# A change to a kernel

A Trainium2 kernel in raw Bass. Each change is traced through the code before it is run; then its result is given, and at the end why.

## The inputs

From the reference program:

~~~python
D_MODEL = 1024
BATCH = 1
SEQ = 256
DEPTH = 2
GRID_W = 64
CTX_LEN = 256
N_SUB = 3
D_FF = 2816
NA_HEADS = 8
NA_HEAD_DIM = 64
NA_KH = 8
NA_KW = 16
ML_HEADS = 4
ML_HEAD_DIM = 128
ML_CHUNK = 128
ROPE_THETA = 10000.0
SG_CHUNK = 128
SG_WIDTH = 2048
SG_GROUPS = 8
NA_WIDTH = NA_HEADS * NA_HEAD_DIM
ML_WIDTH = ML_HEADS * ML_HEAD_DIM
MIX_WIDTH = NA_WIDTH + ML_WIDTH
N_GATES = 4 * ML_HEADS
P_EVEN = 3 * NA_WIDTH + 4 * ML_WIDTH + N_GATES
SPLITS = (NA_WIDTH, 2 * NA_WIDTH, 3 * NA_WIDTH, 3 * NA_WIDTH + ML_WIDTH, 3 * NA_WIDTH + 2 * ML_WIDTH,
          3 * NA_WIDTH + 3 * ML_WIDTH, 3 * NA_WIDTH + 4 * ML_WIDTH)
N_EVEN = (DEPTH + 1) // 2
N_ODD = DEPTH // 2
EPS = 1e-6
HEAD_DIM = 64
BLOCK = 128
A_HEADS = 8
A_KV_HEADS = 2
WINDOW = 128
B_HEADS = 8
FOX_BIAS_INIT = 3.0
C_HEADS = 8
IDX_HEADS = 4
IDX_DIM = 64
DSA_TOPK_MAX = 256
D_HEADS = 8
MLA_Q_RANK = 256
MLA_KV_RANK = 128
MLA_NOPE = 64
MLA_ROPE = 32
MLA_V = 64
N_EXPERTS = 16
N_GROUPS = 4
TOPK_GROUPS = 1
def setup_inputs(seed=0):
    out = dict(first_inputs(seed))
    for name, value in second_inputs(seed + 1).items():
        if name != "x":
            out[name + "_2"] = value
    return out
def setup_inputs(seed=0):
    import zlib
    import numpy as np
    out = dict(_drawn_inputs(seed))
    spreads = {}
    factors = {'na_rpb': 8.0,
     'ml_head_g': 4.599,
     'sg_ln_g': 4.643,
     'sg_ln_b': 8.0,
     'even_b_f_2': 64.0,
     'even_sinks_2': 5.742,
     'odd_q_norm_2': 8.0,
     'odd_kv_norm_2': 8.0}
    for name, (base, spread) in spreads.items():
        noise = np.random.default_rng([zlib.crc32(name.encode()), seed]).standard_normal(out[name].shape)
        drawn = base * np.exp(spread * noise) if base else spread * noise
        out[name] = jnp.asarray(drawn.astype(out[name].dtype))
    for name, factor in factors.items():
        out[name] = (out[name] * factor).astype(out[name].dtype)
    return out
~~~

## The kernel

This version passes the check below. Parts that the changes do not touch are left out, as marked.

~~~python
from contextlib import ExitStack, nullcontext
import numpy as np
import concourse.bass as bass
from concourse import mybir
F32 = mybir.dt.float32
F32R = mybir.dt.float32r
I32 = mybir.dt.int32
ALU = mybir.AluOpType
ACT = mybir.ActivationFunctionType
AX = mybir.AxisListType
P = 128
D = 1024
KC = 8
T = 256
# ... lines 15 to 20 left out
NM = 3
BIG = 1e30
ALPHA = float(4 ** 0.25)
class Signal:
    def __init__(self, sem, step=1):
        self.sem, self.step, self.count, self.at = sem, step, 0, {}
# ... lines 27 to 35 left out
    def then_inc(self, sem, n):
        return self
# ... lines 38 to 49 left out
class Lane:
    def __init__(self, e):
        self.e, self.heard, self.counting = e, {}, isinstance(e, Counting)
    def wait_ge(self, signal, *key):
        n = signal.count if not key else signal.at.get(key, 0) if self.counting else signal.at[key]
# ... lines 55 to 60 stand in the diff
OD_UNITS = (1, 2, 4, 5, 7)
W1 = T + 2
HALF = T + 2
class ModSums:
    def __init__(self):
        self.block, self.ready = 2 * KC, []
    def advance(self, n):
        first, self.block = self.block, min(self.block + n, 18 * KC)
        self.ready += [i // KC for i in range(first, self.block) if i % KC == KC - 1]
        return range(first, self.block)
# ... lines 71 to 75 left out
def program(nc, dram):
    ctx = ExitStack()
    def signal(name, step=1):
        return Signal(ctx.enter_context(nc.semaphore(name)), step)
    def sb(where, name, shape, dt=F32):
        return where.enter_context(nc.sbuf_tensor(name, shape, dt))
    result = signal("s_result")
# ... lines 83 to 88 stand in the diff
    mod_in = [signal(f"s_mod{i}", 16) for i in range(NM)]
    first_in = [signal(f"s_first{k}", 16) for k in range(KC)]
    bias_in = [signal(f"s_bias{i}", 16) for i in range(2)]
    x_in = signal("s_x", 16)
    out_sent = [signal(f"s_out{k}", 16) for k in range(0, KC, 2)]
    const_in = {}
    banks = [ctx.enter_context(nc.psum_tensor(f"bank{i}", [P, 512], F32)) for i in range(8)]
    bank_of = {}
# ... lines 97 to 100 left out
    hh = sb(ctx, "hh", [P, KC, HALF + W1], F32R)
    hl = sb(ctx, "hl", [P, KC, HALF + W1], F32R)
# ... lines 103 to 113 left out
        const_in[name] = signal("s_c_" + name, 16)
# ... lines 115 to 118 left out
    ident = const(ctx, "ident", [P, P])
# ... lines 120 to 144 left out
        a.st = sb(where, f"st_{name}", [P, 4, units])
# ... lines 146 to 207 left out
        sg.one = sb(ph, "sgone", [1, P], F32R)
        sg.st = sb(ph, "sst", [P, 2, 8])
# ... lines 210 to 230 left out
    def moe_room(l):
        q = Room()
        moes.append(q)
        with ExitStack() as ph:
            q.rw = const(ph, f"rw{l}", [P, KC, 16], dram["rw"])
            q.rb = const(ph, f"rb{l}", [P, 16], dram["rb"].partition_broadcast(P))
            q.first = const(ph, f"first{l}", [P, 16], dram["first"].partition_broadcast(P))
            q.R = [sb(ph, f"R{l}_{i}", [P, 2, 16]) for i in range(6)]
# ... lines 239 to 242 left out
            q.sm = sb(ph, f"sm{l}", [P, 8, 2])
            q.tri = const(ph, f"tri{l}", [P, P], dram["tri"])
            q.iota = const(ph, f"iota{l}", [P, T], dram["iota"].partition_broadcast(P))
# ... lines 246 to 253 stand in the diff
            q.gG = sb(ph, f"gG{l}", [P, 2, 4])
            q.H = sb(ph, f"mH{l}", [P, 2, 512])
            q.s = sb(ph, f"ms{l}", [P, 2, 512])
# ... lines 257 to 260 left out
    with ExitStack() as mx:
        od.Y = sb(mx, "Y3", [P, 2, D])
# ... lines 263 to 293 left out
    first = [r[:] for r in raw] + [ffns[1].mods[:, i, :] for i in range(2)] + [r[:] for r in raw[2:]]
    order = []
# ... lines 296 to 301 left out
    NA = [("na", qb, h) for pair in range(4) for qb in range(2) for h in (2 * pair, 2 * pair + 1)]
# ... lines 303 to 318 left out
    def tensor_program(e):
        w = Lane(e)
        order.clear()
        st = Room()
        st.tile, st.turn, st.kept, st.drain, st.host, st.units = 0, 0, set(), {}, False, iter(())
        mods = ModSums()
        def mm(out, lhsT, rhs, start, stop):
            return e.matmul(out, lhsT, rhs, start=start, stop=stop, skip_group_check=True)
        def claim(b, key, by, *drained):
            if b in st.drain:
                w.wait_ge(*st.drain[b])
            st.drain[b] = (by, *drained)
            bank_of[key] = b
            return banks[b]
        def bank(key, by, *drained):
            while st.turn % 8 in st.kept:
                st.turn += 1
            st.turn += 1
            return claim((st.turn - 1) % 8, key, by, *drained)
        def fill(n, cols=T):
# ... lines 339 to 341 left out
            if b in st.drain:
                w.wait_ge(*st.drain[b])
# ... lines 344 to 347 left out
        def tiles(names):
            i, at = divmod(st.tile, TILES)
            if at == 0:
# ... lines 351 to 354 left out
                if i:
                    w.wait_ge(slab_low, "slab", i)
# ... lines 357 to 429 left out
        def first_mods():
            rows = [bank(("row", i), act_out, "held", i) for i in range(3)]
            for k in range(KC):
                w.wait_ge(first_in[k], 0)
# ... lines 434 to 440 left out
                if k == 6:
                    b = bank(("first root",), act_out, "rs", 0)
                    w.wait_ge(dve_out, "diag", 0)
                    mm(b[:], ones[:], rs[:], True, True).then_inc(*result("first root"))
# ... lines 445 to 452 left out
            w.wait_ge(const_in["ident"], 0)
            for m in range(12):
                ins = e.transpose(b[:, 2 * m:2 * m + 2], held[m // 4][:, P * (m % 4):P * (m % 4) + P], ident[0:2, 0:2])
            ins.then_inc(*result("first mods"))
# ... lines 457 to 466 left out
        def ffn(u, nm):
            f = ffns[u]
            l, j, n, nw = f.l, f.j, f.n, len(f.terms)
            for half, nf in enumerate(f.parts):
# ... lines 471 to 489 left out
                last = half == len(f.parts) - 1
# ... lines 491 to 578 left out
        def squares_beside(nm):
            def after(d):
# ... lines 581 to 596 left out
        def mixer0():
# ... lines 598 to 605 left out
            def values(kd, hd, k):
                w.wait_ge(act_out, "nav", 3)
                return na.vt[:, k, 64 * hd:64 * hd + 64]
# ... lines 609 to 778 left out
        def even_mixer():
# ... lines 780 to 794 left out
            def values(kd, hd, k):
                if kd == "sw":
                    w.wait_ge(act_out, "eva", 1)
                    return ev.vA[:, k, 64 * (hd // 4):64 * (hd // 4) + 64]
                w.wait_ge(act_out, "evb", 1)
                return ev.vB[:, k, 64 * hd:64 * hd + 64]
# ... lines 801 to 880 left out
        def odd_mixer():
# ... lines 882 to 956 left out
            def values(kd, hd, k):
                w.wait_ge(act_out, "ovd", 1)
                w.wait_ge(dve_out, "ovw", 1)
                return od.vD[:, k, 64 * hd:64 * hd + 64] if kd == "la" else od.vw[:, k, 0:64]
# ... lines 961 to 1004 left out
        def moe(l):
# ... lines 1006 to 1014 left out
            w.wait_ge(act_out, "aff", l)
            for s_ in range(2):
                ins = e.transpose(b[:, 16 * s_:16 * s_ + 16], q.rows[:, P * s_:P * s_ + P], ident[0:16, 0:16])
# ... lines 1018 to 1024 stand in the diff
            one = q.gs[:, 1, :].rearrange("p (q g) -> p q g", q=2)
            b = bank(("rank", l), dve_out, "flag", l)
            w.wait_ge(dve_out, "gates", l)
            w.wait_ge(const_in[f"tri{l}"], 0)
            mm(b[:, 0:4], q.tri[:], one[:, 0, :], True, True)
            mm(b[:, 4:8], q.tri[:], one[:, 1, :], True, False)
# ... lines 1031 to 1078 stand in the diff
                        claim(b, ("gate", l, g, x, b), act_out, "silu m", l, g, x)
                    product(x, 0, bs, "moe a", l, g, x)
                def up(x):
                    bs = (2, 3)[0:S]
                    for b in bs:
                        claim(b, ("up", l, g, x, b), dve_out, "mH", l, g, x)
                    product(x, 1, bs, "moe b", l, g, x)
                def turn_h(x):
                    bs = (3,) if S == 1 else (2, 3)
                    for b in bs:
                        claim(b, ("turn h", l, g, x, b), dve_out, "HL", l, g, x)
# ... lines 1090 to 1094 left out
                def down(x, *cs):
                    for c in cs:
                        for half in range(2):
                            bs = (4 + half, 6 + half)[0:S]
                            if x == 0 and c == 0:
                                for b in bs:
                                    claim(b, ("down", l, g, b), dve_out, "YL", l, g, half)
                            w.wait_ge(dve_out, "HL", l, g, x)
                            wmov([("mdn", l, 4 * g + x, c, 4 * half + d) for d in range(4)], [banks[b][:] for b in bs],
                                 [q.HH[:, x % 2, c, o] for _, o in blocks], [q.HL[:, x % 2, c, o] for _, o in blocks],
                                 x == 0 and c == 0, x == 3 and c == 3, "down", l, g, x, c, half)
# ... lines 1106 to 1112 stand in the diff
                back(2, 3)
                gate(1)
                back(4, 5)
# ... lines 1116 to 1130 left out
                if g < 3:
                    gather(g + 1, n, (2, 3))
                down(3, 0, 1)
# ... lines 1134 to 1140 stand in the diff
                down(3, 3)
            def groups(n):
                gather(0, n, range(KC))
# ... lines 1144 to 1146 left out
                for b in range(8):
                    if b < 2:
                        st.drain[b] = (act_out, "silu m", l, 3, 3)
                    elif b == 2:
                        st.drain[b] = (act_out, "PT", l, 3)
                    elif b == 3:
                        st.drain[b] = (dve_out, "HL", l, 3, 3)
# ... lines 1154 to 1168 stand in the diff
            st.kept.difference_update((2, 3))
            scatter(3, 2, lambda d: sum_of(2 * l + 1, d, "moe x", l, 3, d))
            for d in (KC - 2, KC - 1):
                sum_of(2 * l + 1, d, "moe x", l, 3, d)
        first_mods()
        st.host = True
        ffn(1, 0)
        st.host = False
# ... lines 1177 to 1196 left out
    def scalar_program(e):
        w = Lane(e)
        st = Room()
        st.tile, st.split, st.fine, st.selection, st.units = 0, 0, False, iter(()), iter(())
        def split_upto(n):
            while st.split < min(n, 4 * len(order)):
# ... lines 1203 to 1205 left out
                w.wait_ge(raw_in[i % NR], "slab", i)
                if i >= NB:
                    w.wait_ge(result, "slab", i - NB)
                e.activation(wh[i % NB][:, o], raw[i % NR][:, o], ACT.Copy).then_inc(*slab_high(st.split + m))
# ... lines 1210 to 1234 left out
        def fold_shift(nm, *free):
            row, shift, _ = fold_terms[nm]
# ... lines 1237 to 1239 left out
            e.activation(hh[:, :, o:o + 2], mvec(row, shift).unsqueeze(2).to_broadcast([P, KC, 2]), ACT.Copy).then_inc(*act_out("shift", nm))
        def fold(nm, k, *x):
# ... lines 1242 to 1246 left out
            e.activation(hh[:, k, o:o + T], X[:, k, 0:T], ACT.Copy, scale=g[:, k:k + 1]).then_inc(*act_out("zh", nm, k))
# ... lines 1248 to 1250 left out
        def first_mods():
# ... lines 1252 to 1257 left out
            w.wait_ge(result, "first root")
            e.activation(rs[:], banks[bank_of["first root",]][:], ACT.Copy).then_inc(*act_out("rs", 0))
            w.wait_ge(result, "row", KC - 1)
            for i, row in enumerate([macc[0:2, 0, 0, 0:512], macc[0:2, 0, 0, 512:D], macc[0:2, 1, 0, 0:512]]):
                e.activation(row, banks[bank_of["row", i]][0:2, :], ACT.Copy).then_inc(*act_out("held", i))
        def norm(nm, terms, tmp, *h_free):
            if h_free:
                w.wait_ge(result, "h read", *h_free)
            for u in range(KC * len(terms)):
                if nm == 0:
# ... lines 1268 to 1271 left out
                    e.activation(hh[:, k, T * wi:T * wi + T], tmp[:, u % 4, :], ACT.Copy).then_inc(*act_out("hh", nm, u))
                    continue
                wi, k = divmod(u, KC)
                row, shift, _ = terms[wi]
                w.wait_ge(dve_out, "tmp", nm, u)
                e.activation(hh[:, k, T * wi:T * wi + T], tmp[:, u % 4, :], ACT.Identity,
                             bias=mvec(row, shift)[:, k:k + 1]).then_inc(*act_out("hh", nm, u))
        def ffn(u, nm):
            f = ffns[u]
            n = f.n
            for half, nf in enumerate(f.parts):
                f0 = sum(f.parts[:half])
                for i in range(f0, f0 + nf):
# ... lines 1285 to 1299 left out
                    e.activation(f.H[:, i - f0, :], f.f[:, i % 2, 0:n], ACT.Copy).then_inc(*act_out("H", u, i))
                last = half == len(f.parts) - 1
# ... lines 1302 to 1314 left out
        def attention(name, units, a):
            for u in range(len(units) + 4):
                v = u - 2
                if 0 <= v < len(units):
# ... lines 1319 to 1323 left out
                    e.activation(a.ET[:, v % 3, 0:n], banks[2 + v % 2][:, 0:n], ACT.Copy).then_inc(*act_out("ET", name, v))
# ... lines 1325 to 1342 left out
        def turn_out(name, c, h_free):
            w.wait_ge(result, "turn", name, c)
            w.wait_ge(result, "h read", *h_free)
            e.activation(hh[:, c, 0:T], banks[bank_of["turn", name, c]][:, 0:T], ACT.Copy).then_inc(*act_out("turn h", name, c))
        def mixer0():
# ... lines 1348 to 1350 left out
            for q in range(4):
                e.activation(na.vt[:, q, :], banks[bank_of["nav", q]][:], ACT.Copy).then_inc(*act_out("nav", q))
# ... lines 1353 to 1464 left out
        def gating_mixer():
# ... lines 1466 to 1476 left out
            for n in range(4):
                taken(4 * KC)
                w.wait_ge(result, "sgv", n)
                if n == 0:
                    w.wait_ge(const_in["sgbs"], 0)
                    e.activation(sg.bh[:], sg.bs[:], ACT.Copy).then_inc(*act_out("sg bias"))
                    e.activation(sg.one[:], ones[0:1, :], ACT.Copy).then_inc(*act_out("sg one"))
# ... lines 1484 to 1496 left out
            def gating(m):
# ... lines 1498 to 1501 left out
                e.activation(z, sg.u[:, m, :], ACT.Copy).then_inc(*act_out("z", m))
# ... lines 1503 to 1521 left out
        def scaled_parts(nm, bias, parts, h_free=()):
            for k in range(KC):
# ... lines 1524 to 1526 left out
                if parts:
# ... lines 1528 to 1530 left out
                    e.activation(hh[:, k, 0:T], X[:, k, 0:T], ACT.Copy).then_inc(*act_out("sp", nm, k))
# ... lines 1532 to 1536 left out
        def even_mixer():
# ... lines 1538 to 1550 left out
            for q in range(2):
                e.activation(ev.vA[:, q, :], banks[bank_of["eva", q]][:, 0:P], ACT.Copy, scale=ev.rt[:, q:q + 1]).then_inc(*act_out("eva", q))
# ... lines 1553 to 1558 left out
            for q in range(2):
                e.activation(ev.vB[:, q, :], banks[bank_of["evb", q]][:], ACT.Copy, scale=ev.rt[:, q:q + 1]).then_inc(*act_out("evb", q))
            attend(1)
            def turned(i):
                w.wait_ge(result, "turn", "ev", i)
                e.activation(hh[:, 2 * i:2 * i + 2, T:2 * T], banks[bank_of["turn", "ev", i]][:].rearrange("p (c t) -> p c t", c=2),
                             ACT.Copy).then_inc(*act_out("turn h", "ev", i))
# ... lines 1566 to 1597 left out
        def odd_mixer():
# ... lines 1599 to 1605 left out
            def high():
                for k in range(3):
                    w.wait_ge(dve_out, "oc", k)
                    e.activation(od.ch[:, k, :], od.cq[:, k, :], ACT.Copy).then_inc(*act_out("och", k))
            def p(chunks, key, dst, scale=1.0, m0=0, pumps=False, units=(0, 0), middle=None):
                for m in range(m0, m0 + chunks):
# ... lines 1612 to 1621 left out
                    e.activation(dst(m), banks[bank_of[key, m]][:, 0:T], ACT.Copy, scale=scale).then_inc(*act_out(key, m))
# ... lines 1623 to 1646 left out
            for m in range(4):
                taken(1)
                w.wait_ge(result, "ukvk", m)
                e.activation(od.kn[:, m, :], banks[bank_of["ukvk", m]][:, 0:T], ACT.Copy).then_inc(*act_out("ukvk", m))
# ... lines 1651 to 1654 left out
            for q in range(2):
                e.activation(od.vD[:, q, :], banks[bank_of["ovd", q]][:], ACT.Copy).then_inc(*act_out("ovd", q))
# ... lines 1657 to 1661 left out
            def turned(i):
                w.wait_ge(result, "turn", "od", i)
                e.activation(hh[:, 2 * i:2 * i + 2, T:2 * T], banks[bank_of["turn", "od", i]][:].rearrange("p (c t) -> p c t", c=2),
                             ACT.Copy).then_inc(*act_out("turn h", "od", i))
# ... lines 1666 to 1676 left out
        def moe(l, *before):
# ... lines 1678 to 1682 left out
            for s_ in range(2):
                for half in range(2):
                    w.wait_ge(result, "xt", l, s_, half)
# ... lines 1686 to 1695 stand in the diff
                def ended(ins, last, *key):
                    if last:
                        ins.then_inc(*act_out(*key))
                def gate(x):
# ... lines 1700 to 1703 left out
                    for s_, last, _ in blocks:
                        b = banks[x % 2 if S == 1 else s_]
                        ended(e.activation(q.s[:, s_, :], b[:], ACT.Silu), last, "silu m", l, g, x)
# ... lines 1707 to 1730 left out
                if g < 3:
                    gather(g + 1, n, (4, 5))
                taken(KC)
# ... lines 1734 to 1740 stand in the diff
                w.wait_ge(result, "down", l, g, 3)
                w.wait_ge(pool_out, "zero", l)
                for half in range(2):
                    o = slice(512 * half, 512 * half + 512)
                    for s_, last, _ in blocks:
                        ended(e.activation(q.YH[:, s_, o], banks[4 + 2 * s_ + half][:], ACT.Copy), last, "YH", l, g, half)
            def groups(n):
                gather(0, n, range(KC))
# ... lines 1749 to 1762 stand in the diff
        ffn(1, 0)
        root(1, 2 * T)
        norm(1, [(0, 3, 4), (2, 3, 4)], tmpm, 1)
# ... lines 1766 to 1778 left out
        st.fine = True
        odd_mixer()
        st.fine = False
# ... lines 1782 to 1784 left out
    def vector_program(e):
        w = Lane(e)
        st = Room()
        st.tile, st.split, st.fine, st.host, st.selection, st.units = 0, 0, False, False, iter(()), iter(())
        mods = ModSums()
        def split_upto(n):
            while st.split < min(n, 4 * len(order)):
# ... lines 1792 to 1794 left out
                w.wait_ge(slab_high, st.split + m)
                e.tensor_tensor(wl[i % NB][:, o], raw[i % NR][:, o], wh[i % NB][:, o].bitcast(F32), ALU.subtract).then_inc(*slab_low(st.split + m))
# ... lines 1797 to 1814 left out
        def mod_block(n):
            g, k = divmod(n, KC)
            src = mring[:, n % NM, :]
            w.wait_ge(mod_in[n % NM], n)
# ... lines 1819 to 1848 left out
        def first_mods():
            e.memset(ones[:], 1.0).then_inc(*dve_out("ones"))
            for k in range(KC):
                w.wait_ge(first_in[k], 0)
# ... lines 1853 to 1861 left out
                if k == 5:
                    w.wait_ge(result, "ssq", 0, KC - 1)
                    e.tensor_scalar(rt[:], banks[bank_of["ssq", 0]][:, 0:4], 1.0 / D, 1e-6, ALU.mult, ALU.add).then_inc(*dve_out("mean", 0))
                    w.wait_ge(act_out, "root", 0)
                    e.reciprocal(rt[:], rt[:]).then_inc(*dve_out("inverse", 0))
                    w.wait_ge(const_in["ident"], 0)
# ... lines 1868 to 1871 left out
            for k in range(KC):
                w.wait_ge(x_in, 0)
                e.tensor_tensor(ffns[1].xr[:, k, :], X[:, k, :], rs[:], ALU.mult).then_inc(*dve_out("xr", k))
            split_upto(1)
            w.wait_ge(result, "first mods")
# ... lines 1877 to 1881 left out
        def fold_begin(nm):
# ... lines 1883 to 1890 left out
            e.tensor_tensor(hl[:, :, o:o + 2], mvec(row, shift).unsqueeze(2).to_broadcast([P, KC, 2]), hh[:, :, o:o + 2].bitcast(F32),
                            ALU.subtract).then_inc(*dve_out("shift", nm))
        def fold(nm, k):
# ... lines 1894 to 1896 left out
            e.scalar_tensor_tensor(hl[:, k, o:o + T], X[:, k, 0:T], g[:, k:k + 1], hh[:, k, o:o + T].bitcast(F32), ALU.mult,
                                   ALU.subtract).then_inc(*dve_out("zl", nm, k))
# ... lines 1899 to 1902 left out
        def first_norm(terms, tmp):
            w.wait_ge(dve_out, "gv", 0, len(terms) - 1)
            U = KC * len(terms)
            for u in range(U + 1):
                if u < U:
                    k, wi = divmod(u, len(terms))
                    row, shift, _ = terms[wi]
                    if u >= 4:
                        w.wait_ge(dve_out, "hl", 0, u - 4)
# ... lines 1912 to 1914 left out
                if u:
                    k, wi = divmod(u - 1, len(terms))
                    c = slice(T * wi, T * wi + T)
                    w.wait_ge(act_out, "hh", 0, u - 1)
                    e.tensor_tensor(hl[:, k, c], tmp[:, (u - 1) % 4, :], hh[:, k, c].bitcast(F32), ALU.subtract).then_inc(*dve_out("hl", 0, u - 1))
                if u % 4 == 0 and u < U:
                    split_upto(u // 4 + 1)
        def norm(nm, g, terms, n, tmp):
# ... lines 1923 to 1933 left out
            for u in range(U + 1):
                if u < U:
# ... lines 1936 to 1939 left out
                    if u >= 4:
                        w.wait_ge(dve_out, "hl", nm, u - 4)
                    e.scalar_tensor_tensor(tmp[:, u % 4, :], X[:, k, c], GV[:, wi, k:k + 1], rs[:, c], ALU.mult,
                                           ALU.mult).then_inc(*dve_out("tmp", nm, u))
                if u:
                    wi, k = divmod(u - 1, KC)
                    c = slice(T * wi, T * wi + T)
                    row, shift, _ = terms[wi]
                    w.wait_ge(act_out, "hh", nm, u - 1)
                    e.scalar_tensor_tensor(hl[:, k, c], tmp[:, (u - 1) % 4, :], mvec(row, shift)[:, k:k + 1], hh[:, k, c].bitcast(F32),
                                           ALU.add, ALU.subtract).then_inc(*dve_out("hl", nm, u - 1))
# ... lines 1951 to 2504 left out
        def odd_mixer():
# ... lines 2506 to 2524 left out
            for k in range(3):
                w.wait_ge(act_out, "och", k)
                e.tensor_tensor(od.cl[:, k, :], od.cq[:, k, :], od.ch[:, k, :].bitcast(F32), ALU.subtract).then_inc(*dve_out("ocl", k))
# ... lines 2528 to 2580 left out
            def turned(i):
                w.wait_ge(act_out, "turn h", "od", i)
                e.tensor_tensor(hl[:, 2 * i:2 * i + 2, T:2 * T], banks[bank_of["turn", "od", i]][:].rearrange("p (c t) -> p c t", c=2),
                                hh[:, 2 * i:2 * i + 2, T:2 * T].bitcast(F32), ALU.subtract).then_inc(*dve_out("turn l", "od", i))
# ... lines 2585 to 2600 left out
        def moe(l, *before):
            q = moes[l]
            aff, sl, m1, e1, e2, gt = q.R
            one = q.gs[:, 1, :].rearrange("p (q g) -> p q g", q=2)
# ... lines 2605 to 2625 left out
            w.wait_ge(const_in[f"first{l}"], 0)
            behind()
            step(e.tensor_tensor(tmp, tmp, bc(q.first[:, 0:4], 2), ALU.mult), "order")
            behind()
            step(e.tensor_reduce(q.sm[:, 1, :], tmp, AX.X, ALU.max), "first")
# ... lines 2631 to 2641 left out
            step(e.memset(q.top[:, :, 2:8], -4 * BIG), "two")
# ... lines 2643 to 2649 left out
            behind()
            step(e.tensor_reduce(q.sm[:, 2, :], gt[:], AX.X, ALU.add), "weight")
            behind()
# ... lines 2653 to 2658 stand in the diff
            step(e.tensor_copy(q.rank[:], b[:, 0:8].rearrange("p (q g) -> p q g", q=2)), "rank")
            behind()
            step(e.tensor_reduce(q.most[:], b[0:1, 8:12], AX.X, ALU.max), "most")
# ... lines 2662 to 2665 left out
            for g in range(4):
                for t in range(2):
                    e.tensor_scalar(q.Pm[:, g, t, :], q.iota[:], q.rank[:, t, g:g + 1], one[:, t, g:g + 1],
                                    ALU.is_equal, ALU.mult).then_inc(*dve_out("pm", l, g))
            def scatter(g, b0, ds=range(KC)):
                for d in ds:
                    w.wait_ge(result, "scat", l, g, d)
                    if g:
                        w.wait_ge(dve_out, "moe x", l, g - 1, d)
# ... lines 2675 to 2684 stand in the diff
                behind()
                e.tensor_copy(q.gG[:, 0:S, :], banks[3][:, 0:4 * S].rearrange("p (s x) -> p s x", x=4)).then_inc(*dve_out("ge", l, g))
            def group(g, n):
                S = n // P
                blocks = [(s_, s_ == S - 1, slice(P * s_, P * s_ + P)) for s_ in range(S)]
                def ended(ins, last, *key):
                    if last:
                        ins.then_inc(*dve_out(*key))
                def back(*ds):
# ... lines 2694 to 2738 left out
                for half in range(2):
                    o = slice(512 * half, 512 * half + 512)
                    w.wait_ge(act_out, "YH", l, g, half)
                    w.wait_ge(pool_out, "zero", l)
                    for s_, last, _ in blocks:
                        ended(e.tensor_tensor(q.YL[:, s_, o], banks[4 + 2 * s_ + half][:], q.YH[:, s_, o].bitcast(F32), ALU.subtract),
                              last, "YL", l, g, half)
            def groups(n):
                gather(0, n, range(KC))
# ... lines 2748 to 2761 stand in the diff
        norm(0, 0, [(0, 0, 1), (2, 0, 1)], 2 * T, ffns[1].tmp)
        st.host = True
        ffn(1, 0)
        st.host = False
# ... lines 2766 to 2782 left out
        st.fine = True
        odd_mixer()
        st.fine = False
# ... lines 2786 to 2788 left out
    def pool_program(e):
# ... lines 2790 to 2797 left out
        def mod(n):
            g, k = divmod(n, KC)
            l, term = divmod(g, 9)
            e.dma_start(mring[:, n % NM, :], dram["wmod"][l, P * k:P * k + P, D * term:D * term + D]).then_inc(*mod_in[n % NM](n))
        for name in ("ident", "bmod", "ng", "lng"):
            load(name)
        w.wait_ge(first_in[KC - 1], 0)
# ... lines 2805 to 2812 left out
        for u in range(16):
            if u >= 2:
                w.wait_ge(dve_out, "bias sum", u - 2)
            _, qb, h = NA[u]
            e.dma_start(na.bias[:, 0, u % 2, :], dram["nabias"][:, h, qb, :]).then_inc(*bias_in[u % 2](u))
# ... lines 2818 to 2826 left out
        for l, before in ((0, "even phase"), (1, "odd phase")):
# ... lines 2828 to 2834 left out
            e.memset(moes[l].YH[:, 1, :].bitcast(F32), 0.0).then_inc(*pool_out("zero h", l))
            e.memset(moes[l].YL[:, 1, :].bitcast(F32), 0.0).then_inc(*pool_out("zero", l))
    def sync_program(e):
        w = Lane(e)
        e.dma_start(cvec[:], dram["cvec"]).then_inc(*const_in["cvec"](0))
        for k in range(KC):
# ... lines 2841 to 2843 left out
            e.dma_start(first[k], dram["wmod"][0, P * k:P * k + P, 0:2 * D]).then_inc(*first_in[k](0))
            if k == 1:
                e.dma_start(X[:], dram["xT"]).then_inc(*x_in(0))
        for i in range(len(order)):
# ... lines 2848 to 2850 left out
            else:
                w.wait_ge(slab_low, "slab", i - NR)
            e.dma_start(raw[i % NR][:], dram["wstream"][i]).then_inc(*raw_in[i % NR]("slab", i))
        for k in range(0, KC, 2):
            w.wait_ge(act_out, "ln x", 10, k + 1)
            e.dma_start(dram["out"][:, k:k + 2, :], X[:, k:k + 2, 0:T]).then_inc(*out_sent[k // 2](0))
        for sent in out_sent:
# ... lines 2858 to 2864 stand in the diff
        run(Counting())
    tables = [dict(s.at) for s in signals]
    for s in signals:
        s.count = 0
    block = ctx.enter_context(nc.Block())
    @block.sync
    def _(e):
        sync_program(e)
    @block.gpsimd
    def _(e):
        pool_program(e)
    @block.scalar
    def _(e):
        scalar_program(e)
    @block.vector
    def _(e):
        vector_program(e)
    @block.tensor
    def _(e):
# ... lines 2884 to 2887 left out
def shape_constants():
# ... lines 2889 to 2924 left out
    def blocks(a):
# ... lines 2926 to 2930 left out
    st = np.clip(col - 8, 0, 48)
# ... lines 2932 to 2969 left out
def stream(a, order):
# ... lines 2971 to 2989 left out
    two = {"min": mi, "mgate": mg, "ein": ein, "oin": oin,
# ... lines 2991 to 2998 left out
        elif n in outs:
# ... lines 3000 to 3019 left out
def kernel(**inputs):
# ... lines 3021 to 3025 left out
    dram = {n: nc.dram_tensor("in_" + n, v.shape, F32, kind="ExternalInput").ap() for n, v in arrays.items()}
    dram["out"] = nc.dram_tensor("out_0", (P, KC, T), F32, kind="ExternalOutput").ap()
    order = program(nc, dram)
# ... lines 3029 to 3032 left out
~~~

## The check

Each version is built for the chip and then run in the instruction-level simulator with its race detector on. The run must end, and the outputs must be finite and agree with the reference within bounds. A version can fail by a data race, a semaphore race, a deadlock, NaN or inf, wrong values, a read of memory that it has not written, or a refusal by the build. The simulator fills memory that was never written with NaN and refuses most reads of bytes that still belong to an earlier tile.

## Change 1, to the kernel above

~~~diff
--- before.py
+++ after.py
@@ -55,6 +55,8 @@
         if self.heard.get(signal, 0) < n:
             self.heard[signal] = n
             self.e.wait_ge(signal.sem, n)
+def operand(l, g, d, S):
+    return ("two", l, g - g % 2, d) if S == 1 else ("one", l, g, d | 1)
 def bc(ap, n):
     return ap.unsqueeze(1).to_broadcast([P, n, ap.shape[-1]])
 SELECTION_STEPS = 14
@@ -83,6 +85,9 @@
     act_out = signal("s_act_out")
     dve_out = signal("s_dve_out")
     pool_out = signal("s_pool_out")
+    gathered = signal("s_gathered")
+    operand_high = signal("s_op_high")
+    operand_low = signal("s_op_low")
     slab_high = signal("s_slab_high")
     slab_low = signal("s_slab_low")
     raw_in = [signal(f"s_raw{i}", 16) for i in range(NR)]
@@ -246,8 +251,9 @@
             q.rank = sb(ph, f"rank{l}", [P, 2, 4])
             q.most = sb(ph, f"most{l}", [1, 1])
             q.flag = sb(ph, f"flag{l}", [1, 1], I32)
-            q.Pm = sb(ph, f"Pm{l}", [P, 4, 2, T])
-            q.Xt = sb(ph, f"Xt{l}", [P, 2, D])
+            q.Pm = sb(ph, f"Pm{l}", [P, 4, 2, T], F32R)
+            q.Xt = sb(ph, f"XtH{l}", [P, 2, D], F32R)
+            q.Xl = sb(ph, f"XtL{l}", [P, 2, D], F32R)
             q.YH = sb(ph, f"YH{l}", [P, 2, D], F32R)
             q.YL = sb(ph, f"YL{l}", [P, 2, D], F32R)
             q.PT = sb(ph, f"PT{l}", [P, 2 * T], F32R)
@@ -1018,7 +1024,7 @@
             ins.then_inc(*result("aff t", l))
             for s_ in range(2):
                 for half in range(2):
-                    b = bank(("xt", l, s_, half), act_out, "xt", l, s_, half)
+                    b = bank(("xt", l, s_, half), dve_out, "xt l", l, s_, half)
                     for d in range(4):
                         ins = e.transpose(b[:, P * d:P * d + P], X[:, 4 * half + d, P * s_:P * s_ + P], ident[:])
                     ins.then_inc(*result("xt", l, s_, half))
@@ -1031,48 +1037,58 @@
             mm(b[:, 4:8], ones[:], one[:, 0, :], False, True)
             mm(b[:, 8:12], ones[:], one[:, 0, :], True, False)
             mm(b[:, 8:12], ones[:], one[:, 1, :], False, True).then_inc(*result("rank", l))
-            def scatter(g, b0, after=None, ds=range(KC)):
+            def scatter(g, b0, after=None, ds=range(KC), S=2):
                 for d in ds:
                     b = claim(b0 + d % 2, ("scat", l, g, d), dve_out, "moe x", l, g, d)
                     w.wait_ge(act_out, "PT", l, g)
                     w.wait_ge(dve_out, "YL", l, g, d // 4)
                     w.wait_ge(pool_out, "zero", l)
-                    w.wait_ge(pool_out, "zero", l)
-                    for s_ in range(2):
+                    for s_ in range(S):
                         o = slice(T * s_, T * s_ + T)
                         mm(b[:, 0:T], q.YH[:, s_, P * d:P * d + P], q.PT[:, o], s_ == 0, False)
-                        ins = mm(b[:, 0:T], q.YL[:, s_, P * d:P * d + P], q.PT[:, o], False, s_ == 1)
+                        ins = mm(b[:, 0:T], q.YL[:, s_, P * d:P * d + P], q.PT[:, o], False, s_ == S - 1)
                     ins.then_inc(*result("scat", l, g, d))
                     if after is not None and d >= 2:
                         after(d - 2)
             def gather(g, n, ds):
-                w.wait_ge(act_out, "xt", l, 1, 1)
-                w.wait_ge(dve_out, "pm", l, g)
+                S = n // P
+                if S == 1 and g % 2:
+                    return
+                w.wait_ge(dve_out, "xt l", l, 1, 1)
+                w.wait_ge(dve_out, "pm", l, g + 2 - S)
                 for d in ds:
-                    b = claim(d % 2, ("xe", l, g, d), dve_out, "xe l", l, g, d)
-                    for s_ in range(2):
-                        ins = mm(b[:, 0:n], q.Xt[:, s_, P * d:P * d + P], q.Pm[:, g, s_, 0:n], s_ == 0, s_ == 1)
-                    ins.then_inc(*result("xe", l, g, d))
+                    b = claim(d % 2, ("xe", l, g, d), operand_low, *operand(l, g, d, S))
+                    for x in (q.Xt, q.Xl):
+                        for s_ in range(2):
+                            first, last = x is q.Xt and s_ == 0, x is q.Xl and s_ == 1
+                            if S == 1:
+                                ins = mm(b[:, 0:T].rearrange("p (a b) -> p a b", b=P), x[:, s_, P * d:P * d + P], q.Pm[:, g:g + 2, s_, 0:P], first, last)
+                            else:
+                                ins = mm(b[:, 0:T], x[:, s_, P * d:P * d + P], q.Pm[:, g, s_, :], first, last)
+                    if S == 1 or d % 2:
+                        ins.then_inc(*gathered(*operand(l, g, d, S)))
             def gates(g, n):
                 b = claim(3, ("ge", l, g), dve_out, "ge", l, g)
                 for s_ in range(n // P):
                     for t in range(2):
-                        ins = mm(b[:, 4 * s_:4 * s_ + 4], q.Pm[:, g, t, P * s_:P * s_ + P], q.R[5][:, t, 4 * g:4 * g + 4], t == 0, t == 1)
+                        ins = mm(b[:, 4 * s_:4 * s_ + 4], q.Pm[:, g, t, P * s_:P * s_ + P].bitcast(F32), q.R[5][:, t, 4 * g:4 * g + 4], t == 0, t == 1)
                 ins.then_inc(*result("ge", l, g))
-            def places(g):
+            def places(g, S):
                 b = claim(2, ("pt", l, g), act_out, "PT", l, g)
-                for s_ in range(2):
+                for s_ in range(S):
                     for t in range(2):
-                        ins = e.transpose(b[:, T * s_ + P * t:T * s_ + P * t + P], q.Pm[:, g, t, P * s_:P * s_ + P], ident[:])
+                        ins = e.transpose(b[:, T * s_ + P * t:T * s_ + P * t + P],
+                                          q.Pm[:, g, t, P * s_:P * s_ + P].bitcast(F32), ident[:])
                 ins.then_inc(*result("pt", l, g))
             def group(g, n):
                 S = n // P
                 blocks = [(s_, slice(P * s_, P * s_ + P)) for s_ in range(S)]
+                mine = [slice(P * (g % 2), P * (g % 2) + P)] if S == 1 else [c for _, c in blocks]
                 def product(x, o, bs, *key):
                     for k in range(KC):
-                        w.wait_ge(dve_out, "xe l", l, g, k)
+                        w.wait_ge(operand_low, *operand(l, g, k, S))
                         wmov([("mgu", l, 4 * g + x, o, c, k) for c in range(4)], [banks[b][:] for b in bs],
-                             [hh[:, k, c] for _, c in blocks], [hl[:, k, c] for _, c in blocks], k == 0, k == KC - 1, *key)
+                             [hh[:, k, c] for c in mine], [hl[:, k, c] for c in mine], k == 0, k == KC - 1, *key)
                 def gate(x):
                     bs = (x % 2,) if S == 1 else (0, 1)
                     for b in bs:
@@ -1106,7 +1122,7 @@
                     result.mark("down", l, g, x)
                 def back(*ds):
                     if g:
-                        scatter(g - 1, 6, None, ds)
+                        scatter(g - 1, 6, None, ds, S)
                 gate(0)
                 back(0, 1)
                 up(0)
@@ -1134,7 +1150,7 @@
                 if g < 3:
                     gather(g + 1, n, (4, 5))
                 down(3, 2)
-                places(g)
+                places(g, S if g < 3 else 2)
                 if g < 3:
                     gather(g + 1, n, (6, 7))
                     gates(g + 1, n)
@@ -1154,15 +1170,15 @@
                     else:
                         st.drain[b] = (dve_out, "YL", l, 3, b % 2)
             w.wait_ge(dve_out, "flag", l)
-            was = (result.count, dict(w.heard), dict(st.drain), st.tile, len(order))
+            was = (result.count, dict(w.heard), dict(st.drain), st.tile, len(order), gathered.count)
             with e.If(e.value_load(q.flag[0:1, 0:1], min_val=0, max_val=1) == 0):
                 groups(P)
-            now, heard = result.count, w.heard
-            result.count, w.heard, st.drain, st.tile = was[0], dict(was[1]), dict(was[2]), was[3]
+            now, heard = (result.count, gathered.count), w.heard
+            result.count, w.heard, st.drain, st.tile, gathered.count = was[0], dict(was[1]), dict(was[2]), was[3], was[5]
             del order[was[4]:]
             with e.Else():
                 groups(T)
-            assert result.count == now
+            assert (result.count, gathered.count) == now
             w.heard = {s: min(n, heard[s]) for s, n in w.heard.items() if s in heard}
             st.kept.update((2, 3))
             sums_begin(2 * l + 1)
@@ -1686,10 +1702,15 @@
                     e.activation(q.Xt[:, s_, 512 * half:512 * half + 512], banks[bank_of["xt", l, s_, half]][:],
                                  ACT.Copy).then_inc(*act_out("xt", l, s_, half))
             def gather(g, n, ds):
+                S = n // P
+                if S == 1 and g % 2:
+                    return
                 w.wait_ge(result, "h read", *(("moe", l, g - 1) if g else ("wo0", "wo1")[l:l + 1]))
                 for d in ds:
-                    w.wait_ge(result, "xe", l, g, d)
-                    e.activation(hh[:, d, 0:n], banks[bank_of["xe", l, g, d]][:, 0:n], ACT.Copy).then_inc(*act_out("xe", l, g, d))
+                    w.wait_ge(gathered, *operand(l, g, d, S))
+                    ins = e.activation(hh[:, d, 0:T], banks[d % 2][:, 0:T], ACT.Copy)
+                    if S == 1 or d % 2:
+                        ins.then_inc(*operand_high(*operand(l, g, d, S)))
             def group(g, n):
                 S = n // P
                 blocks = [(s_, s_ == S - 1, slice(P * s_, P * s_ + P)) for s_ in range(S)]
@@ -1734,7 +1755,8 @@
                 w.wait_ge(result, "pt", l, g)
                 if g:
                     w.wait_ge(result, "scat", l, g - 1, KC - 1)
-                e.activation(q.PT[:], banks[2][:], ACT.Copy).then_inc(*act_out("PT", l, g))
+                o = slice(0, T * (S if g < 3 else 2))
+                e.activation(q.PT[:, o], banks[2][:, o], ACT.Copy).then_inc(*act_out("PT", l, g))
                 if g < 3:
                     gather(g + 1, n, (6, 7))
                 taken(KC)
@@ -1749,14 +1771,15 @@
                 for g in range(4):
                     group(g, n)
             w.wait_ge(dve_out, "flag", l)
-            was = (act_out.count, slab_high.count, dict(w.heard), st.tile, st.split)
+            was = (act_out.count, slab_high.count, dict(w.heard), st.tile, st.split, operand_high.count)
             with e.If(e.value_load(q.flag[0:1, 0:1], min_val=0, max_val=1) == 0):
                 groups(P)
-            now, heard = (act_out.count, slab_high.count), w.heard
+            now, heard = (act_out.count, slab_high.count, operand_high.count), w.heard
             act_out.count, slab_high.count, w.heard, st.tile, st.split = was[0], was[1], dict(was[2]), was[3], was[4]
+            operand_high.count = was[5]
             with e.Else():
                 groups(T)
-            assert now == (act_out.count, slab_high.count)
+            assert now == (act_out.count, slab_high.count, operand_high.count)
             w.heard = {s: min(n, heard[s]) for s, n in w.heard.items() if s in heard}
         first_mods()
         norm(0, [(0, 0, 1), (2, 0, 1)], ffns[1].tmp)
@@ -2653,6 +2676,12 @@
             step(e.reciprocal(q.sm[:, 3, :], q.sm[:, 2, :]), "1/weight")
             behind()
             e.tensor_tensor(gt[:], gt[:], q.sm[:, 3, :].unsqueeze(2).to_broadcast([P, 2, 16]), ALU.mult).then_inc(*dve_out("gates", l))
+            for s_ in range(2):
+                for half in range(2):
+                    c = slice(512 * half, 512 * half + 512)
+                    w.wait_ge(act_out, "xt", l, s_, half)
+                    e.tensor_tensor(q.Xl[:, s_, c], banks[bank_of["xt", l, s_, half]][:], q.Xt[:, s_, c].bitcast(F32),
+                                    ALU.subtract).then_inc(*dve_out("xt l", l, s_, half))
             b = banks[bank_of["rank", l]]
             w.wait_ge(result, "rank", l)
             behind()
@@ -2675,10 +2704,14 @@
                     e.scalar_tensor_tensor(X[:, d, 0:T], X[:, d, 0:T], ALPHA if g == 0 else 1.0, banks[b0 + d % 2][:, 0:T], ALU.mult,
                                            ALU.add).then_inc(*dve_out("moe x", l, g, d))
             def gather(g, n, ds):
+                S = n // P
+                if S == 1 and g % 2:
+                    return
                 for d in ds:
-                    w.wait_ge(act_out, "xe", l, g, d)
-                    e.tensor_tensor(hl[:, d, 0:n], banks[bank_of["xe", l, g, d]][:, 0:n], hh[:, d, 0:n].bitcast(F32),
-                                    ALU.subtract).then_inc(*dve_out("xe l", l, g, d))
+                    w.wait_ge(operand_high, *operand(l, g, d, S))
+                    ins = e.tensor_tensor(hl[:, d, 0:T], banks[d % 2][:, 0:T], hh[:, d, 0:T].bitcast(F32), ALU.subtract)
+                    if S == 1 or d % 2:
+                        ins.then_inc(*operand_low(*operand(l, g, d, S)))
             def gates(g, n):
                 S = n // P
                 w.wait_ge(result, "ge", l, g)
@@ -2748,14 +2781,15 @@
                 gates(0, n)
                 for g in range(4):
                     group(g, n)
-            was = (dve_out.count, slab_low.count, dict(w.heard), st.tile, st.split)
+            was = (dve_out.count, slab_low.count, dict(w.heard), st.tile, st.split, operand_low.count)
             with e.If(e.value_load(q.flag[0:1, 0:1], min_val=0, max_val=1) == 0):
                 groups(P)
-            now, heard = (dve_out.count, slab_low.count), w.heard
+            now, heard = (dve_out.count, slab_low.count, operand_low.count), w.heard
             dve_out.count, slab_low.count, w.heard, st.tile, st.split = was[0], was[1], dict(was[2]), was[3], was[4]
+            operand_low.count = was[5]
             with e.Else():
                 groups(T)
-            assert now == (dve_out.count, slab_low.count)
+            assert now == (dve_out.count, slab_low.count, operand_low.count)
             w.heard = {s: min(n, heard[s]) for s, n in w.heard.items() if s in heard}
             scatter(3, 2)
         first_mods()
@@ -2858,7 +2892,7 @@
             w.wait_ge(sent, 0)
         for landed in const_in.values():
             w.wait_ge(landed, 0)
-    signals = [result, act_out, dve_out, pool_out, slab_high, slab_low, *raw_in, *mod_in, *first_in, *bias_in, x_in, *out_sent, *const_in.values()]
+    signals = [result, act_out, dve_out, pool_out, gathered, operand_high, operand_low, slab_high, slab_low, *raw_in, *mod_in, *first_in, *bias_in, x_in, *out_sent, *const_in.values()]
     tensor_program(Counting())
     dram["wstream"] = nc.dram_tensor("in_wstream", (len(order), P, SLAB), F32, kind="ExternalInput").ap()
     for run in (scalar_program, vector_program, pool_program, sync_program):
~~~

### Trace

**Step 1. The hunks.**
- `operand(l, g, d, S)`: key builder, `("two", l, even g, d)` or `("one", l, g, d|1)`.
- Three new step-1 semaphores: `gathered`, `operand_high`, `operand_low`.
- `q.Pm` and `q.Xt` become F32R; `q.Xl` is new, `[P, 2, D]` F32R, 8192 bytes per partition.
- Tensor `xt`: the banks are drained by `dve_out "xt l"`.
- Tensor `scatter`: gains `S`, and a doubled `zero` wait goes. `gather` handles pairs for S=1. `gates` and `places` bitcast; `product` reads `mine`.
- Calls pass `S`; `places(g, S if g < 3 else 2)`.
- If/Else bookkeeping takes in the three counters on three engines.
- Scalar `gather` and `PT` width; vector `Xl` block and `gather`; the `signals` list.

**Step 2. Counts across If and Else.** For S=1, `gather` runs at g=0 and g=2, with 8 increments each, 16 in all. For S=2, four g with increments at d=1,3,5,7 give 16. `operand_high` and `operand_low` use the same test `S == 1 or d % 2`. Each counter is restored before Else and asserted equal afterwards. The Then-only keys carry "two" and the Else-only keys "one", so neither overwrites the other. All three signals are in `signals`, so their counts are reset between passes.

**Step 3. Can `d|1` deadlock for S=2?** For d=0 the tensor engine claims bank 0, then for d=1 bank 1, and increments `gathered` at d=1. Scalar waits for that value, copies bank 0, copies bank 1 and increments. Vector follows and raises `operand_low`. For d=2 the claim of bank 0 waits on `operand_low` of ("one", g, 1), which needs nothing later. The last trip, d=6, waits on key 5. The printed calls use whole pairs or `range(KC)`; the call for (0, 1) is in omitted lines. Dropping the even increments relies on completion order: the Trainium skill's tensor engine page says that matmuls complete in program order and that ScalarE and VectorE are strict FIFO. The cross-engine wait stands on the later instruction, which closes it.

**Step 4. Operand reuse for S=1.** `gather(0)` fills `hh[:, d, 0:256]`: columns 0:128 hold group 0 and 128:256 hold group 1, because the moving operand is `q.Pm[:, g:g+2, s_, 0:P]` with output `(a b)`, b=128. Group 1 reads `mine = slice(128, 256)`. Does anything overwrite it before then? During group 0, `gather(1)` returns at once on all three engines. During group 1, `gather(2)` on scalar waits for `"h read", ("moe", l, 1)`, the mark after group 1's operand reads. Vector writes `hl` only after `operand_high`. Group 3 has `g - g % 2 = 2`, the right key. At g=0 the wait is on `wo0` or `wo1`, and the Else branch already wrote the full 0:T behind the same wait.

**Step 5. `pm` waits.** `g + 2 - S` is g+1 for S=1: 1, then 3. `gates(1)` and `gates(3)` come after those waits, though their gathers return. For S=2 it is g. Vector writes all Pm before `groups`, and the key's final value covers both t.

**Step 6. PSUM banks 0 and 1.** In group 0 with S=1, gate x=0 claims bank 0, whose drain is `operand_low` of d=6; x=1 claims bank 1 after d=7. In group 1, gate 0 claims bank 0 behind `silu m` of (0, 2), the last S=1 user. `gather(2)` then claims behind silu drains. Scalar and vector read `banks[d % 2]`, the bank that tensor claimed. Vector waits on `operand_high` after scalar's read, so they do not read one bank together.

**Step 7. The accumulation.** Start is set only for `q.Xt`, s_=0, and stop only for `q.Xl`, s_=1; the four matmuls cover the same 256 columns. 256 fp32 is inside a bank. No other group is open in that bank.

**Step 8. `xt` banks and the `Xl` write.** Vector waits on `act_out "xt"` for each half, reads the same bank as scalar, and subtracts `q.Xt.bitcast(F32)`. Could tensor be stuck on a bank whose drain is "xt l"? The next claim is "rank", and vector emits `xt l` after "gates" but before waiting on "rank". Scalar's copies wait only on `result "xt"` in the printed lines. No cycle appears. The tensor reader waits on `dve_out "xt l", l, 1, 1`, the last of four; that also implies scalar's Xt writes. The tensor_tensor has one PSUM input and one SBUF input, which the Trainium skill's PSUM page allows.

**Step 9. Dtypes.** `x` and `q.Pm` are both F32R in the gather. `gates` pairs the bitcast Pm with F32 `q.R[5]`; `places` pairs it with F32 `ident`. Pm is written by vector directly as F32R and holds 0 or 1. Xt and Xl are written by scalar and vector as F32R. High plus low keeps the value that the former F32 gather carried. No other printed line uses Xt or Pm.

**Step 10. PT and scatter widths.** For S=1 and g=0,1,2, `places` fills bank 2 columns 0:256, scalar copies `o = slice(0, 256)`, and `scatter(g, ..., S=1)` reads only PT 0:256, `YH[:, 0]` and `YL[:, 0]`. Stop falls on s_=0's second matmul. The final scatter after the If uses S=2: it reads PT 256:512 and `YH[:, 1]`. At g=3 `places` uses 2 blocks and the copy is 512 wide, so PT is fully written. `YH[:, 1]` and `YL[:, 1]` come from the Pool memsets, with the remaining `w.wait_ge(pool_out, "zero", l)` in front. The removed line was a duplicate. No stale or NaN columns are read.

**Step 11. Orders lost with the skipped gathers.** For S=1, odd g no longer makes tensor wait on a fresh vector subtract. Is a buffer such as `q.s` held only by that? Tensor waits on `HL` of (g, 3) before `down(3, ...)`, and vector issues that after the `mH` that reads `q.s`; the next gate's result comes later. YH is rewritten by scalar after `scat` (g-1, 7), a wait still in the PT block. PT is guarded by the same wait. The order holds.

**Step 12. Space and aliasing.** 8 KiB is added per moe room, and YH, YL and PT move up. The total cannot be formed from the printed lines, nor can the Pool waits at 2828-2834 be checked against moved neighbours. Xl itself is written after `result "xt"` and scalar's copy, hence after both engines' mixer work, and is last read where Xt is.

**Step 13. Weighing.** No fault is found in the printed lines. The riskiest new access is group 1's read of `hh` columns 128:256 in the one-block branch, closed by the `"h read", ("moe", l, g - 1)` wait together with the early return for odd g. The remaining doubt is placement of the shifted room and its space. The forecast is a pass.

Verdict before the run: it passes the check (chance of passing: 83 in 100).

### Result

The version passed the check. It also gave the right result on a Trainium2 chip.

## Why change 1 passed

A near version failed with a data race:

~~~text
PsumBankConflict: PSUM bank conflict (core 0): DVE READ(bank0) and the earlier Activation READ(bank0) both use PSUM bank 0, partitions 0-31, and nothing orders them: the earlier instruction is Activation instruction #838 and engine DVE is only synchronized with Activation instructions through #837.
Prior Instruction I-3074 : ACT Activation out=[dt.float32r@hh_set+128:[[4128, 128], [1, 128]]] in=[dt.float32@bank0_set+128:[[512, 128], [1, 128]], 0, 1, 0] func=ActivationFunctionType.Copy  update:S[s_act_out]++1
[cut]
~~~

From that version to this one (the hunks that bear on the fault; 9 others are left out):

~~~diff
--- before.py
+++ after.py
@@ -1700,16 +1703,13 @@
                                  ACT.Copy).then_inc(*act_out("xt", l, s_, half))
             def gather(g, n, ds):
-                if n == P and g % 2:
+                S = n // P
+                if S == 1 and g % 2:
                     return
                 w.wait_ge(result, "h read", *(("moe", l, g - 1) if g else ("wo0", "wo1")[l:l + 1]))
                 for d in ds:
-                    if n == P:
-                        w.wait_ge(result, "xe", l, g, d)
-                        for i in range(2):
-                            c = slice(P * i, P * i + P)
-                            e.activation(hh[:, d, c], banks[bank_of["xe", l, g, d]][:, c], ACT.Copy).then_inc(*act_out("xe", l, g + i, d))
-                    else:
-                        w.wait_ge(result, "xe 2", l, g, d | 1)
-                        e.activation(hh[:, d, 0:T], banks[d % 2][:, 0:T], ACT.Copy).then_inc(*act_out("xe", l, g, d))
+                    w.wait_ge(gathered, *operand(l, g, d, S))
+                    ins = e.activation(hh[:, d, 0:T], banks[d % 2][:, 0:T], ACT.Copy)
+                    if S == 1 or d % 2:
+                        ins.then_inc(*operand_high(*operand(l, g, d, S)))
             def group(g, n):
                 S = n // P
@@ -2704,12 +2705,12 @@
                                            ALU.add).then_inc(*dve_out("moe x", l, g, d))
             def gather(g, n, ds):
-                if n == P and g % 2:
+                S = n // P
+                if S == 1 and g % 2:
                     return
                 for d in ds:
-                    for i in range(2 if n == P else 1):
-                        c = slice(P * i, P * i + n)
-                        w.wait_ge(act_out, "xe", l, g + i, d)
-                        e.tensor_tensor(hl[:, d, c], banks[d % 2][:, c], hh[:, d, c].bitcast(F32),
-                                        ALU.subtract).then_inc(*dve_out("xe l", l, g + i, d))
+                    w.wait_ge(operand_high, *operand(l, g, d, S))
+                    ins = e.tensor_tensor(hl[:, d, 0:T], banks[d % 2][:, 0:T], hh[:, d, 0:T].bitcast(F32), ALU.subtract)
+                    if S == 1 or d % 2:
+                        ins.then_inc(*operand_low(*operand(l, g, d, S)))
             def gates(g, n):
                 S = n // P
~~~

The place most likely to break is the moment when both engines read one gather bank. In the one-block branch each `d` now has a single `e.activation(hh[:, d, 0:T], banks[d % 2][:, 0:T], ACT.Copy)` carrying one `operand_high` increment, and DVE waits for it before reading the bank. In the two-block branch the increment sits on the odd copy. The key `d | 1` makes DVE wait until both banks have been read, and the next claims wait on `operand_low`.

The near version split the one-block copy into columns 0:128 and 128:256, each with its own `act_out("xe", l, g + i, d)`. DVE began its `i = 0` subtract after the first increment. The message shows this: Activation #838 writes `hh_set+128` from `bank0_set+128`, the second half at `d = 0`, while DVE is synchronized only through #837. The columns are disjoint, but the bank is shared.

The deciding rule is in the message and in the Trainium skill's PSUM page: two engines on one bank and quadrant need an order, reads against reads included.

The near version also used the same `"xe"` keys in both branches with different increment orders. The "two" and "one" keys remove that hazard, whose effect was not run separately.

The trace in hindsight. The forecast was right. Step 6 decided it: "Vector waits on `operand_high` after scalar's read, so they do not read one bank together". Step 3 covers the paired S=2 increments, and step 2 the separate keys. Step 13 ranked the `hh` columns 128:256 as riskiest, though the near fault lay in the bank reads. The pass settles step 12's doubt about space for the build; the omitted Pool waits raised no report. Step 3's (0, 1) call and step 12's Pool waits rested on left-out lines.

To carry over. When one PSUM bank is evacuated by two engines and the copy is split or its increments thinned, check that the second engine's wait covers the first engine's last read of that bank, even where the columns are disjoint.
